# A change to a kernel

A Trainium2 kernel in raw Bass. Each change is traced through the code before it is run; then its result is given, and at the end why.

## The inputs

From the reference program:

~~~python
D_MODEL = 1024
BATCH = 1
SEQ = 512
DEPTH = 1
GRID_W = 64
CTX_LEN = 256
D_FF = 2816
MACARON_WEIGHT = 0.5
S5_WIDTH = 512
S5_GROUP = 16
S5_GROUPS = S5_WIDTH // S5_GROUP
S5_STATE = 64
GLA_HEADS = 4
GLA_DK = 64
GLA_DV = 128
GLA_KEY = GLA_HEADS * GLA_DK
GLA_VAL = GLA_HEADS * GLA_DV
GLA_GATE_RANK = 16
GLA_GATE_NORM = 16.0
GLA_CHUNK = 64
N_DIR = 2
N_BRANCH = 2
N_MOD = 9
RMS_EPS = 1e-6
D_IN = S5_WIDTH + 2 * GLA_KEY + 2 * GLA_VAL + N_DIR * GLA_GATE_RANK + N_BRANCH * D_MODEL
kernel_name = 'hybrid_s5_gla_macaron_dit_layer'
f32 = jnp.float32
~~~

The reference program's inputs, by name, type and shape:

~~~text
x: float32 [1, 512, 1024]
c: float32 [1, 1024]
ctx: float32 [1, 256, 1024]
c_ctx: float32 [1024]
ada_w: float32 [1, 1024, 9216]
ada_b: float32 [1, 9216]
ffn1_norm: float32 [1, 1024]
ffn1_w_gate: float32 [1, 1024, 2816]
ffn1_w_up: float32 [1, 1024, 2816]
ffn1_w_down: float32 [1, 2816, 1024]
mix_norm: float32 [1, 1024]
w_in: float32 [1, 1024, 4128]
s5_lambda_re: float32 [1, 2, 32, 64]
s5_lambda_im: float32 [1, 2, 32, 64]
s5_log_dt: float32 [1, 2, 32]
s5_b_re: float32 [1, 2, 32, 64, 16]
s5_b_im: float32 [1, 2, 32, 64, 16]
s5_c_re: float32 [1, 2, 32, 16, 64]
s5_c_im: float32 [1, 2, 32, 16, 64]
s5_d: float32 [1, 512]
s5_glu_w: float32 [1, 512, 512]
s5_glu_b: float32 [1, 512]
s5_out: float32 [1, 512, 1024]
gla_gate_up: float32 [1, 2, 16, 256]
gla_gate_b: float32 [1, 2, 256]
gla_norm: float32 [1, 512]
gla_out: float32 [1, 512, 1024]
w_o: float32 [1, 1024, 1024]
ffn2_norm: float32 [1, 1024]
ffn2_w_gate: float32 [1, 1024, 2816]
ffn2_w_up: float32 [1, 1024, 2816]
ffn2_w_down: float32 [1, 2816, 1024]
final_norm: float32 [1024]
~~~

## The kernel

This version passes the check below. Parts that the changes do not touch are left out, as marked.

~~~python
from contextlib import ExitStack
import math
import numpy as np
import concourse.bass as bass
from concourse import mybir
F32 = mybir.dt.float32
F32R = mybir.dt.float32r
I32 = mybir.dt.int32
ALU = mybir.AluOpType
ACT = mybir.ActivationFunctionType
AX = mybir.AxisListType
P = 128
D = 1024
KD = D // P
FF = 2816
NL, NC = 512, 256
NT = NL + NC
# ... lines 18 to 28 left out
RANK = 16
# ... lines 30 to 34 left out
SEG = 4
# ... lines 36 to 40 left out
class Seg:
    def __init__(self, jobs, tiles, side, late=False):
        self.jobs, self.step = jobs, 2 if side else 1
        self.down0 = 2 * tiles * self.step
        self.count = self.down0 + (2 * KD if late else KD)
    def gu(self, v):
        return self.jobs + v * self.step
    def side(self, v):
        return self.jobs + v * self.step + 1
    def down(self, k):
        return self.jobs + self.down0 + k
    def down_ctx(self, k):
        return self.jobs + self.down0 + KD + k
class Part:
    def __init__(self, reps, tiles, side, late, segs, units, jobs):
        self.reps, self.tiles, self.side, self.segs, self.units, self.jobs = reps, tiles, side, segs, units, jobs
        self.late = late
        self.useg = 2 * tiles + 4
        self.jseg = Seg(0, tiles, side, late).count
def _parts(spec):
    parts, segs, units, jobs = [], 0, 0, 0
    for reps, tiles, side, late in spec:
        p = Part(reps, tiles, side, late, segs, units, jobs)
        parts.append(p)
        segs, units, jobs = segs + reps, units + reps * p.useg, jobs + reps * p.jseg
# ... lines 66 to 83 left out
UNIT, JOB = {}, {}
# ... lines 85 to 105 left out
NADA = 9 * KD
# ... lines 107 to 124 left out
    for name, count, jobs in (("k", 2, JOB["k"]), ("q0", 1, JOB["q0"]), ("glr", 1, JOB["glr"]), ("q1", 1, JOB["q1"]), ("v", 4, JOB["v"]),
                              ("gb", 8, JOB["gb"]), ("ga", 8, JOB["ga"]), ("wo", 4, JOB["wo"])):
# ... lines 127 to 149 left out
def build(nc, a, out):
# ... lines 151 to 172 left out
    h_hi = place("h_hi", [P, KD, NT], F32R)
    h_lo = place("h_lo", [P, KD, NT], F32R)
# ... lines 175 to 179 left out
    mod = place("mod", [P, NADA, 2], F32)
    amul = place("amul", [P, 3, KD, 2], F32)
# ... lines 182 to 194 left out
    act_hi = place("act_hi", [P, SEG, NT], F32R)
    act_lo = place("act_lo", [P, SEG, NT], F32R)
    silu = place("silu", [P, 2, NT], F32)
    gu = place("gu", [P, 2, NT], F32)
# ... lines 199 to 222 left out
    glr = mix("glr", [2 * RANK, NT])
# ... lines 224 to 306 left out
    ps = nc.alloc_psum_tensor("ps", [P, 8, 512], F32)
    def lat(j):
        return ps[:, 2 * (j % 4), :]
    def ctx_(j):
        return ps[:, 2 * (j % 4) + 1, :]
# ... lines 312 to 315 left out
    def turned(c):
        return (lat, ctx_)[c % 2](MJ["yt", c // 2])
# ... lines 318 to 320 left out
        return lat(j)[:, c0:c0 + 2 * KD].rearrange("p (t v) -> p t v", v=2)
    def ada_vec(g, v):
        return ada_acc[:, v + ada_acc0(g), :]
    def ada_late(j):
# ... lines 325 to 336 stand in the diff
        return ctx_(JOB["glr"] + 1)[:, 0:NC]
    def rows_lat():
        return ctx_(JOB["q1"])[:, NC:NC + 4]
    def rows_ctx():
        return ctx_(JOB["q1"])[:, NC + 4:NC + 6]
    def rstd_lat():
        return ctx_(JOB["q0"])
    def rstd_ctx():
        return ctx_(JOB["q1"])[:, 0:NC]
    with ExitStack() as es:
        def sem(name):
            return es.enter_context(nc.semaphore(name))
        job_done = sem("job_done")
        slot_read = [sem(f"slot_read{s}") for s in range(4)]
        w_here = [sem(f"w_here{s}") for s in range(4)]
        w_split = sem("w_split")
# ... lines 353 to 372 left out
        act_hi_ok = sem("act_hi_ok")
        act_lo_ok = sem("act_lo_ok")
# ... lines 375 to 384 left out
        hb_hi_ok = sem("hb_hi_ok")
        hb_ok = sem("hb_ok")
# ... lines 387 to 393 left out
        xnc_ok = sem("xnc_ok")
        hc_hi_ok = sem("hc_hi_ok")
        hc_ok = sem("hc_ok")
# ... lines 397 to 402 stand in the diff
        slot_taken = sem("slot_taken")
        s5_act = sem("s5_act")
        s5_dve = sem("s5_dve")
# ... lines 406 to 446 left out
        block = es.enter_context(nc.Block())
        def wait_read(eng, j):
            if j >= 4:
                eng.wait_ge(slot_read[j % 4], j // 4)
        def was_read(eng, j):
            eng.wait_ge(slot_read[j % 4], j // 4 + 1)
        def is_done(eng, j):
            eng.wait_ge(job_done, j + 1)
# ... lines 455 to 462 left out
        def _(sp):
            def unit(n, src, view):
                s = n % 4 if isinstance(n, int) else None
                sp.wait_ge(w_split, n + 1)
# ... lines 467 to 496 left out
            def ffn(first, pre, parts, with_ada):
# ... lines 498 to 500 left out
                def seg(part, i):
                    tiles = part.tiles
                    u0 = first + part.units
# ... lines 504 to 507 left out
                    for v in range(2 * tiles):
# ... lines 509 to 511 left out
                        sp.wait_ge(w_split, n + (v + 1))
# ... lines 513 to 520 left out
                    for v in range(4):
# ... lines 522 to 525 left out
                        sp.wait_ge(w_split, n + (2 * tiles + v + 1))
# ... lines 527 to 559 left out
            sp.wait_ge(xn_ok, 2 * KD)
# ... lines 561 to 612 left out
            for t in range(4):
                for ready, c in ((out_low, slice(0, 512)), (out_high, slice(512, D))):
                    sp.wait_ge(ready, t + 1)
# ... lines 616 to 618 left out
        def _(pool):
            pool.sem_inc(w_split, 4)
# ... lines 621 to 627 left out
            def parts(s, cols, made):
                pool.tensor_scalar(w_hi[:, s, 0:cols], w_raw[:, s, 0:cols], 1.0, 1.0, ALU.mult, ALU.mult)\
                    .then_inc(hi_made, 1)
                pool.wait_ge(hi_made, made)
                pool.tensor_tensor(w_lo[:, s, 0:cols], w_raw[:, s, 0:cols], w_hi[:, s, 0:cols].bitcast(F32),
                                   ALU.subtract).then_inc(w_split, 1)
# ... lines 634 to 637 left out
            def ffn(units, jobs, parts_, fresh):
                def seg(part, i):
                    js = Seg(jobs + part.jobs, part.tiles, part.side)
                    for v in range(part.useg):
# ... lines 642 to 645 left out
                        else:
# ... lines 647 to 649 left out
                            pool.wait_ge(job_done, i * part.jseg + (user + 1))
# ... lines 651 to 657 left out
            while n < UNIT["ffn2"]:
                if n == UNIT["k"]:
                    pool.wait_ge(h_ok, KD + 3)
# ... lines 661 to 675 left out
        def _(pe):
            def split_mm(terms):
                last = None
                first = True
                for n, term in enumerate(terms):
# ... lines 681 to 688 left out
                    first = False
                return last
            def wv(s, k, c):
                return [w[:, s, 0:k * c].rearrange("p (k c) -> p k c", k=k) for w in (w_hi, w_lo)]
# ... lines 693 to 696 left out
            transpose(lat(JOB["vec"])[:, 0:P], vecs[:, :]).then_inc(job_done, 1)
            for k in range(KD):
# ... lines 699 to 704 left out
                last.then_inc(job_done, 1)
            def row_products(g):
# ... lines 707 to 713 left out
                last.then_inc(job_done, 1)
            def turn_row(g, count):
# ... lines 716 to 721 left out
                last.then_inc(job_done, count)
# ... lines 723 to 729 left out
            transpose(lat(j)[:, DG:2 * DG], lam_in[:, 1, :]).then_inc(job_done, 1)
# ... lines 731 to 736 left out
            last.then_inc(job_done, 1)
# ... lines 738 to 742 left out
            def s5_side(i, v, j):
# ... lines 744 to 761 left out
                last.then_inc(job_done, 1)
# ... lines 763 to 768 left out
            def ada_job(g, j):
                pe.wait_ge(acc_ok, ada_added(g, KD))
                wait_read(pe, j)
                ada_sums(ada_cols(j), g).then_inc(job_done, 1)
            def row_sums(j, n):
# ... lines 774 to 778 left out
                last.then_inc(job_done, 1)
            def norm_sum(j, n):
# ... lines 781 to 786 left out
                last.then_inc(job_done, 1)
# ... lines 788 to 793 left out
            def spread(o, tiles, made):
                pe.wait_ge(*made)
                for c, t in enumerate(tiles):
# ... lines 797 to 804 left out
            def half_spread(h):
                pe.wait_ge(rstd_half_ok[h], 1)
                for t in range(2):
                    last = pe.matmul(rstd_half(h)[:, P * t:P * t + P], root[:, 2 * h + t:2 * h + t + 1].to_broadcast([P, P]), ident[:, :],
                                     start=True, stop=True)
                last.then_inc(spread_half_ok[h], 1)
            def first_jobs(units, jobs):
                def part(v, k, c):
                    wh, wl = wv((units + v) % 4, KD, P)
                    for r, (st, h) in enumerate(((wl, h_hi), (wh, h_lo), (wh, h_hi))):
                        last = pe.matmul(lat(jobs + v)[:, c], st[:, k, :], h[:, k, c], start=(k == 0 and r == 0),
# ... lines 816 to 830 stand in the diff
                        half_spread(1)
                        pe.wait_ge(w_split, units + 7)
                        wait_read(pe, jobs + 2)
                    for k in range(KD):
                        part(2, k, c)
            def ffn(units, jobs, parts, n, norms, act_base):
                two = n == NT
                def seg(part, i):
                    tiles = part.tiles
                    u0 = units + part.units
                    un = i * part.useg + u0
                    js = Seg(jobs + part.jobs, tiles, part.side, part.late)
                    def slot_free(j):
                        pe.wait_ge(slot_read[j % 4], j // 4 + i * (part.jseg // 4))
                    joint = 2 if two and part.segs + i == 0 else 0
# ... lines 846 to 862 stand in the diff
                                first_jobs(un, js.jobs)
                            continue
                        s, j = (u0 + v) % 4, js.gu(v)
                        pe.wait_ge(w_split, un + (v + 5))
                        slot_free(j)
                        nth = part.segs + i
                        g = ada_summed(nth)
                        wh, wl = wv(s, KD, P)
                        terms = []
                        for k in range(KD):
                            if v == 0 and part.segs == 0:
                                terms.append((h_ok, KD * norms + k + 1))
                            if two:
                                mv = [(h_hi[:, k, 384 * q:384 * q + 384], h_lo[:, k, 384 * q:384 * q + 384],
                                       (lat, ctx_)[q](j)[:, 0:384]) for q in range(2)]
                            else:
                                mv = [(h_hi[:, k, 0:NL], h_lo[:, k, 0:NL], lat(j))]
                            terms.append((wh[:, k, :], wl[:, k, :], mv))
# ... lines 881 to 887 left out
                        last.then_inc(job_done, 1)
# ... lines 889 to 891 left out
                    def down_step(e, k):
                        v, q = e // 2, e % 2
                        j = js.down(e)
                        if k == 0:
                            if q == 0:
                                pe.wait_ge(w_split, un + (2 * tiles + v + 5))
                            slot_free(j)
                        wh, wl = wv((u0 + 2 * tiles + v) % 4, tiles, 256)
# ... lines 900 to 906 left out
                        if k == tiles - 1:
                            last.then_inc(job_done, 1)
                    def lat_step(e, k):
                        v, q = e // 2, e % 2
                        j = js.down(e)
                        if k == 0:
                            if q == 0:
                                pe.wait_ge(w_split, un + (2 * tiles + v + 5))
                            slot_free(j)
                        wh, wl = wv((u0 + 2 * tiles + v) % 4, tiles, 256)
                        c = slice(P * q, P * q + P)
                        for r, (st, mv) in enumerate(((wl, act_hi), (wh, act_lo), (wh, act_hi))):
                            last = pe.matmul(lat(j), st[:, k, c], mv[:, k, 0:NL], start=(k == 0 and r == 0),
                                             stop=(k == tiles - 1 and r == 2))
                        if k == tiles - 1:
                            last.then_inc(job_done, 1)
                    def ctx_step(e):
                        j = js.down_ctx(e)
                        slot_free(j)
                        wh, wl = wv((u0 + 2 * tiles + e // 2) % 4, tiles, 256)
                        c = slice(P * (e % 2), P * (e % 2) + P)
                        for k in range(tiles):
                            for r, (st, mv) in enumerate(((wl, act_hi), (wh, act_lo), (wh, act_hi))):
# ... lines 930 to 937 stand in the diff
                    for e in range(4, KD):
                        for k in range(tiles):
                            step(e, k)
                    if part.late:
# ... lines 942 to 945 left out
                        spread(rstd_lat(), range(4), (rstd_ok, 1))
# ... lines 947 to 953 left out
            def tall_terms(name, q, j, toks, c=P):
                n = UNIT[name] + q
                wh, wl = wv(n % 4, KD, c)
                terms = []
                for k in range(KD):
                    mv = [(h_hi[:, k, 0:NL], h_lo[:, k, 0:NL], lat(j)[0:c, :])]
                    if toks == NT:
                        mv.append((h_hi[:, k, NL:NT], h_lo[:, k, NL:NT], ctx_(j)[0:c, 0:NC]))
                    terms.append((wh[:, k, :], wl[:, k, :], mv))
                return terms
            def tall_job(name, q, j, toks, c=P):
                pe.wait_ge(w_split, UNIT[name] + q + 5)
                wait_read(pe, j)
                split_mm(tall_terms(name, q, j, toks, c)).then_inc(job_done, 1)
            def wide_job(name, j, cols, rows):
# ... lines 969 to 971 left out
                for k in range(KD):
                    s = (n + k // 2) % 4
                    if k % 2 == 0:
                        terms.append((w_split, n + k // 2 + 5))
                    mv = [(w_hi[:, s, 512 * (k % 2):512 * (k % 2) + 512], w_lo[:, s, 512 * (k % 2):512 * (k % 2) + 512],
# ... lines 977 to 982 stand in the diff
                    for r, (st, h) in enumerate(((wl, h_hi), (wh, h_lo), (wh, h_hi))):
                        last = pe.matmul(lat(j)[0:c, :], st[:, k, :], h[:, k, 0:NL], start=(k == 0 and r == 0),
                                         stop=(k == KD - 1 and r == 2))
                return last
            def contexts(name, q, j, c):
                wh, wl = wv((UNIT[name] + q) % 4, KD, c)
                for k in range(KD):
                    pe.wait_ge(hc_ok, k + 1)
                    for r, (st, h) in enumerate(((wl, h_hi), (wh, h_lo), (wh, h_hi))):
# ... lines 992 to 1006 stand in the diff
            latents("k", 0, JOB["k"], P, 0, KD)
            spread(rstd_ctx(), range(4, 6), (rstdc_ok, 1))
            pe.wait_ge(w_split, UNIT["k"] + 6)
            wait_read(pe, JOB["k"] + 1)
            latents("k", 1, JOB["k"] + 1, P, 0, KD)
            contexts("glr", 0, JOB["glr"], 2 * RANK)
            for q in range(2):
                contexts("k", q, JOB["k"] + q, P)
            def gate_logits(p):
# ... lines 1016 to 1018 left out
                for q in range(2):
                    last = pe.matmul((lat, ctx_)[q](j)[:, 0:384], gate_up[:, d, P * ti:P * ti + P],
                                     glr[:, 384 * q:384 * q + 384], start=True, stop=True)
                last.then_inc(job_done, 1)
            pe.wait_ge(small_in, 16 * (SMALL + 2))
            was_read(pe, JOB["glr"])
# ... lines 1025 to 1031 left out
            for t in range(6):
# ... lines 1033 to 1036 left out
                last.then_inc(job_done, 1)
            def turn_keys(p):
# ... lines 1039 to 1044 left out
                last.then_inc(job_done, 1)
            def scores(p):
# ... lines 1047 to 1053 left out
                last.then_inc(job_done, 1)
            def key_values(p):
# ... lines 1056 to 1058 left out
                for half in range(2):
# ... lines 1060 to 1070 left out
                    last.then_inc(job_done, 1)
            def readout(p):
                ti = p // 2
                pe.wait_ge(s_ok, p + 1)
                for t in range(4):
# ... lines 1076 to 1090 left out
                    last.then_inc(job_done, 1)
# ... lines 1092 to 1104 left out
            def turn_u(b, j):
# ... lines 1106 to 1112 left out
                last.then_inc(job_done, 1)
            def state_inputs(b, j):
# ... lines 1115 to 1125 left out
                last.then_inc(job_done, 1)
            def turn_o(c, j):
# ... lines 1128 to 1131 left out
                last.then_inc(job_done, 1)
# ... lines 1133 to 1145 left out
            def outputs(b):
# ... lines 1147 to 1157 left out
                last.then_inc(job_done, 1)
            def turn_y(p):
# ... lines 1160 to 1164 left out
                for c in (2 * p, 2 * p + 1):
                    for t in range(CH):
                        last = transpose(turned(c)[:, LCH * t:LCH * t + LCH], y_tok[:, t, P * c:P * c + P])
                    last.then_inc(*((turned_ok, 1) if c % 2 == 0 else (job_done, 1)))
            def out_product(name, i, j, yh, yl, ready=None):
                n = merge_unit(name, i)
                pe.wait_ge(w_split, n + 5)
                wait_read(pe, j)
                wh, wl = wv(n % 4, 4, 256)
# ... lines 1174 to 1179 left out
                split_mm(terms).then_inc(job_done, 1)
# ... lines 1181 to 1194 left out
            def out_job(q, j, c):
                n = UNIT["wo"] + q
                pe.wait_ge(w_split, n + 5)
                wait_read(pe, j)
                wh, wl = wv(n % 4, KD, P)
# ... lines 1200 to 1204 left out
                split_mm(terms).then_inc(job_done, 1)
# ... lines 1206 to 1221 left out
            for t in range(4):
# ... lines 1223 to 1228 left out
                last.then_inc(job_done, 1)
        @block.scalar
        def _(act):
            own = [0]
            def link(ins):
                own[0] += 1
                ins.then_inc(act_own, 1)
# ... lines 1236 to 1263 left out
            for v, row in enumerate((104, 112)):
                ins = act.activation(cs[:, :, v], vt[:, row:row + 8], ACT.Silu)
            ins.then_inc(silu_c, 1)
# ... lines 1267 to 1269 left out
            act.activation(root[:, :], root[:, :], ACT.Sqrt, bias=eps[:, :], scale=1.0 / D).then_inc(root_ok, 1)
# ... lines 1271 to 1279 left out
            def s5_trig():
# ... lines 1281 to 1284 left out
                act.activation(s5t[:, 11, :], s5t[:, 10, :], ACT.Sin, bias=halfpi[:, :], scale=-1.0).then_inc(s5_act, 1)
# ... lines 1286 to 1300 left out
            def norm(q, j, n):
# ... lines 1302 to 1316 left out
                for k in range(KD):
                    act.wait_ge(xn_ok, KD * q + k + 1)
                    act.activation(h_hi[:, k, 0:n], gu[:, k % 2, 0:n], ACT.Identity, bias=mod[:, 24 * q + k, 0:1])\
                        .then_inc(h_hi_ok, 1)
# ... lines 1321 to 1324 left out
            def ffn(jobs, parts, n, act_base):
                def seg(part, i):
                    js = Seg(jobs + part.jobs, part.tiles, part.side)
                    g = ADA_START + part.segs + i
                    for f in range(part.tiles):
# ... lines 1330 to 1333 left out
                        act.wait_ge(job_done, (jg + 1) + i * part.jseg)
# ... lines 1335 to 1338 left out
                        if part.side:
                            j = js.side(2 * f)
                            act.wait_ge(job_done, (j + 1) + i * part.jseg)
                            s5_side(i, f, j)
                            s5_out(i, f, (slot_read[j % 4], (j // 4 + 1) + i * (part.jseg // 4)))
                        dst, src = act_hi[:, f, 0:n], lat(ju)
                        if n == NT:
                            dst, src = dst.rearrange("p (b c) -> p b c", b=2), both(ju, 384)
                        act.wait_ge(gu_ok, i * SEG + (act_base + part.segs * SEG + f + 1))
                        act.activation(dst, src, ACT.Copy).then_inc(act_hi_ok, 1)
                        if n == NT and part.segs == 0 and f == 0:
# ... lines 1350 to 1357 left out
                    for i in range(part.reps):
                        seg(part, i)
            act.wait_ge(xn_ok, KD)
            act.wait_ge(shift_ok, 1)
# ... lines 1362 to 1367 stand in the diff
            act.activation(oms[:, 0:1], eps[:, :], ACT.Sqrt)
            for k in range(KD):
                was_read(act, JOB["norm1"] - 2 * KD + k)
                if k >= 2:
# ... lines 1372 to 1375 left out
            act.activation(root[:, 0:4], rows_lat(), ACT.Sqrt, bias=eps[:, :], scale=1.0 / D).then_inc(root_lat, 1)
# ... lines 1377 to 1380 left out
                act.activation(silu[:, k % 2, NL:NT], x[:, k, NL:NT], ACT.Square).then_inc(sqc_ok, 1)
            act.wait_ge(cols_ok, 2)
            ctx_square(0)
# ... lines 1384 to 1390 stand in the diff
            act.wait_ge(rows_done, 2)
            act.activation(root[:, 4:6], rows_ctx(), ACT.Sqrt, bias=eps[:, :], scale=1.0 / D).then_inc(root_ctx, 1)
            def w_major(t):
# ... lines 1394 to 1396 left out
            def evac_tokens(j, dst, n, rows, scale=1.0):
                is_done(act, j)
                ins = act.activation(w_major(dst[:, 0:NL]), row_major(lat(j)[0:rows, :]), ACT.Copy, scale=scale)
                if n == NT:
                    ins = act.activation(dst[:, NL:NT], ctx_(j)[0:rows, 0:NC], ACT.Copy)
                ins.then_inc(slot_read[j % 4], 1)
            for q in range(2):
                evac_tokens(JOB[f"q{q}"], qt[:, q, :], NL, P, DK ** -0.5)
            for k in range(KD):
                act.wait_ge(xnc_ok, k + 1)
                act.activation(h_hi[:, k, NL:NT], gu[:, k % 2, NL:NT], ACT.Identity, bias=mod[:, 24 + k, 1:2])\
# ... lines 1408 to 1410 left out
            for d in range(2):
                act.dma_start(gate_up[RANK * d:RANK * d + RANK, d, :], a["gla_gate_up"][0, d]).then_inc(small_in, 16)
# ... lines 1413 to 1415 left out
            def softplus(p):
# ... lines 1417 to 1420 left out
                link(act.activation(g[:, :].rearrange("p (b c) -> p b c", b=2), both(GJ["z", p], 384), ACT.Abs,
                                    bias=vt[:, 124 + 2 * (p % 2) + p // 2:125 + 2 * (p % 2) + p // 2]))
                link(act.activation(g[:, :], g[:, :], ACT.Exp, scale=-1.0))
                act.activation(g[:, :], g[:, :], ACT.Ln, bias=ones[:, 0:1]).then_inc(z_a, 1)
# ... lines 1425 to 1495 left out
            for name, b, j in CHUNK_JOBS:
# ... lines 1497 to 1499 left out
                if name == "ut":
                    act.activation(ut[:, 4 * b:4 * b + 4, :], lat(j)[:, 0:4 * NCH].rearrange("p (g c) -> p g c", g=4),
                                   ACT.Copy).then_inc(slot_read[j % 4], 1)
                    if b == 3:
                        act.wait_ge(o_rs, 1)
                        act.activation(oms[:, :], oms[:, :], ACT.Sqrt, bias=eps[:, :], scale=1.0 / DV).then_inc(o_rs, 1)
# ... lines 1506 to 1541 left out
            for c in range(4):
                j = MJ["glu", c]
                is_done(act, j)
                act.activation(lat(j), lat(j), ACT.Sigmoid, bias=vt[:, 120 + c:121 + c]).then_inc(glu_sig, 1)
# ... lines 1546 to 1551 left out
            def wo_square(k):
# ... lines 1553 to 1555 left out
                c = slice(0, NL) if k < 4 else HALF[0]
# ... lines 1557 to 1562 left out
            def root_half(h):
                act.wait_ge(rows_half_ok[h], 1)
                act.activation(root[:, 2 * h:2 * h + 2], rows_half(h), ACT.Sqrt, bias=eps[:, :], scale=1.0 / D)\
                    .then_inc(root_half_ok[h], 1)
# ... lines 1567 to 1573 stand in the diff
                wo_square(k)
            root_half(0)
            act.wait_ge(cols_ok, 3)
            wo_square_b(0)
            wo_square_b(1)
            for k in range(KD):
# ... lines 1580 to 1582 left out
                elif k == 4:
# ... lines 1584 to 1587 left out
            ffn(JOB["ffn2"], PARTS2, NL, FF // P)
            norm(3, JOB["norm3"], NL)
            act.wait_ge(rows_ok, 1)
            for t in range(4):
                j = JOB["out"] + t
                is_done(act, j)
                act.activation(out_sb[:, t, 0:512], ctx_(j), ACT.Copy, scale=root[:, t:t + 1]).then_inc(out_low, 1)
        @block.vector
        def _(dve):
            own = [0]
            def link(ins):
                own[0] += 1
                ins.then_inc(dve_own, 1)
                dve.wait_ge(dve_own, own[0])
            TT, TS, STT = dve.tensor_tensor, dve.tensor_scalar, dve.scalar_tensor_tensor
# ... lines 1603 to 1665 left out
            def s5_link(i, ins):
                s5_n[0] += 1
                ins.then_inc(s5_own, 1)
# ... lines 1669 to 1720 left out
            def ada_add(g, k):
# ... lines 1722 to 1724 left out
                for v in range(ada_vecs(g)):
# ... lines 1726 to 1728 left out
                    else:
                        dve.wait_ge(acc_ok, ada_added(g, k - 1) + v + 1)
                        STT(acc, tile, cs[:, k, v:v + 1], acc, ALU.mult, ALU.add).then_inc(acc_ok, 1)
# ... lines 1732 to 1753 left out
            def norm(q, n):
# ... lines 1755 to 1757 left out
                def xn(k):
                    if k >= 2:
                        dve.wait_ge(h_ok, KD * q + k - 1)
                    for c, v in parts:
                        ins = STT(gu[:, k % 2, c], x[:, k, c], amul[:, q, k, v:v + 1], rstd(j, c), ALU.mult, ALU.mult)
                    ins.then_inc(xn_ok, 1)
                    if k == KD - 1:
                        dve.wait_ge(xn_ok, KD * q + KD)
# ... lines 1766 to 1768 left out
                for k in range(KD):
                    if k + 1 < KD:
                        xn(k + 1)
                    dve.wait_ge(xn_ok, KD * q + k + 1)
                    dve.wait_ge(h_hi_ok, KD * q + k + 1)
                    for c, v in parts:
                        ins = STT(h_lo[:, k, c], gu[:, k % 2, c], mod[:, 24 * q + k, v:v + 1],
                                  h_hi[:, k, c].bitcast(F32), ALU.add, ALU.subtract)
                    ins.then_inc(h_ok, 1)
            def ffn(jobs, parts, n, q, act_base):
                def seg(part, i):
                    tiles = part.tiles
                    js = Seg(jobs + part.jobs, tiles, part.side, part.late)
                    a0 = act_base + part.segs * SEG
                    s5_n[0] = 0
                    def done(j):
                        dve.wait_ge(job_done, (j + 1) + i * part.jseg)
# ... lines 1786 to 1790 left out
                    for f_ in range(tiles):
# ... lines 1792 to 1810 left out
                        STT(up, up, 0.5, sl, ALU.mult, ALU.mult).then_inc(gu_ok, 1)
                        dve.wait_ge(gu_ok, i * SEG + (a0 + f_ + 1))
                        dve.wait_ge(act_hi_ok, i * SEG + (a0 + f_ + 1))
                        TT(lo, up, hi.bitcast(F32), ALU.subtract).then_inc(act_lo_ok, 1)
                        dve.wait_ge(act_lo_ok, i * SEG + (a0 + f_ + 1))
# ... lines 1816 to 1834 left out
                    for k in range(KD):
# ... lines 1836 to 1840 left out
                        ins = STT(x[:, k, 0:NL], lat(j), mod[:, g, 0:1], x[:, k, 0:NL], ALU.mult, ALU.add)
                        if n == NT:
                            ins = STT(x[:, k, NL:NT], ctx_(j)[:, 0:NC], mod[:, g, 1:2], x[:, k, NL:NT],
                                      ALU.mult, ALU.add)
                        ins.then_inc(slot_read[j % 4], 1)
# ... lines 1846 to 1859 left out
            def late_down(js):
                def token(k, c, v, j):
                    is_done(dve, j)
                    STT(x[:, k, c], lat(j)[:, 0:c.stop - c.start], mod[:, 16 + k, v:v + 1], x[:, k, c], ALU.mult, ALU.add)\
                        .then_inc(slot_read[j % 4], 1)
                scale_cols(1, 80)
                for k in range(KD):
                    token(k, slice(0, NL), 0, js.down(k))
# ... lines 1868 to 1870 left out
                for k in range(4):
                    token(k, slice(NL, NT), 1, js.down_ctx(k))
                dve.wait_ge(root_lat, 1)
                dve.reciprocal(root[:, 0:4], root[:, 0:4]).then_inc(rstd_ok, 1)
                token(4, slice(NL, NT), 1, js.down_ctx(4))
                dve.wait_ge(spread_done, 1)
                dve.wait_ge(cols_ok, 2)
                mixer_scaled(0)
# ... lines 1879 to 1886 stand in the diff
                    dve.tensor_copy(part, sq).then_inc(done, 1)
                else:
                    dve.wait_ge(done, k)
                    TT(part if k + 1 < KD else whole, part, sq, ALU.add).then_inc(done, 1)
            def lat_add(k):
                square_sum(k, ssq_lat(), ssq[:, 0:NL], silu[:, k % 2, 0:NL], sq_ok, ssq_ok)
            def ctx_add(k):
                square_sum(k, ssq_ctx(), ssq[:, NL:NT], silu[:, k % 2, NL:NT], sqc_ok, ssqc_ok)
# ... lines 1895 to 1908 stand in the diff
                    mixer_low(k)
                ctx_add(KD - 1)
                dve.wait_ge(root_ctx, 1)
                dve.reciprocal(root[:, 4:6], root[:, 4:6]).then_inc(rstdc_ok, 1)
                c = slice(NL, NT)
                dve.wait_ge(spread_done, 2)
                def xn_ctx(k):
                    if k >= 2:
                        dve.wait_ge(hc_ok, k - 1)
                    STT(gu[:, k % 2, c], x[:, k, c], amul[:, 1, k, 1:2], rstd_ctx(), ALU.mult, ALU.mult).then_inc(xnc_ok, 1)
                xn_ctx(0)
                for k in range(KD):
# ... lines 1921 to 1924 left out
                    STT(h_lo[:, k, c], gu[:, k % 2, c], mod[:, 24 + k, 1:2], h_hi[:, k, c].bitcast(F32),
                        ALU.add, ALU.subtract).then_inc(hc_ok, 1)
            def scaled_tile(k, j):
                for c, v in ((slice(0, NL), 0), (slice(NL, NT), 1)):
                    rs = lat(j) if v == 0 else ctx_(j)[:, 0:NC]
                    ins = STT(scaled[:, k, c], x[:, k, c], amul[:, 0, k, v:v + 1], rs, ALU.mult, ALU.mult)
                ins.then_inc(xn_ok, 1)
# ... lines 1932 to 1948 left out
            dve.wait_ge(xn_ok, KD)
# ... lines 1950 to 1952 left out
            dve.tensor_copy(ada_row[:, 0, 512:D], ctx_(j)[0:2, :]).then_inc(row_half_ok, 1)
# ... lines 1954 to 1956 left out
            j = JOB["col0"]
            is_done(dve, j)
            ada_bias(ada_cols(j), 0).then_inc(shift_ok, 1)
# ... lines 1960 to 1967 stand in the diff
            for k in range(5):
                ada_add(ADA_START, k)
            s5_angle()
# ... lines 1971 to 1996 left out
            def masked(p):
                d, j = p % 2, GJ["sc", p]
                is_done(dve, j)
                for hp in range(2):
                    ins = dve.copy_predicated(at_sb[:, d, hp, :, :],
                                              tri[:, d, :].unsqueeze(1).to_broadcast([P, 4, P]).bitcast(I32),
                                              (lat, ctx_)[hp](j).rearrange("p (t c) -> p t c", t=4))
                ins.then_inc(slot_read[j % 4], 1)
# ... lines 2005 to 2084 left out
            def advance(cur, prev, k, shape):
# ... lines 2086 to 2088 left out
                def part(c, r):
                    v = scan_part(c, shape)[r]
                    if len(shape) == 3:
                        v = v.rearrange("p (a b) g -> p a b g", a=shape[0])
                    return v
# ... lines 2094 to 2098 left out
                TT(part(1, slice(*low)), rows(prev, high), rows(c_im, high), ALU.mult).then_inc(scan_step, 1)
                TT(part(1, slice(*high)), rows(prev, low), rows(c_im, low), ALU.mult).then_inc(scan_step, 1)
# ... lines 2101 to 2206 left out
                dve.reciprocal(r, r).then_inc(rstd_half_ok[h], 1)
            def xn_half(h, k):
                c, made, low = HALF[h], (xn_ok, xnb_ok)[h], ((h_ok, 2 * KD), (hb_ok, 0))[h]
                if k == 0:
# ... lines 2211 to 2222 stand in the diff
                if k:
                    sum_a(k - 1)
                for e in ((0, 1), (2, 3), (4, 5), (6, 7), (), (), (), ())[k]:
                    ada_add(ADA_MIX, e)
# ... lines 2227 to 2283 left out
~~~

## The check

Each version is built for the chip and then run in the instruction-level simulator with its race detector on. The run must end, and the outputs must be finite and agree with the reference within bounds. A version can fail by a data race, a semaphore race, a deadlock, NaN or inf, wrong values, a read of memory that it has not written, or a refusal by the build. The simulator fills memory that was never written with NaN and refuses most reads of bytes that still belong to an earlier tile.

## Change 1, to the kernel above

~~~diff
--- before.py
+++ after.py
@@ -325,12 +325,16 @@
         return ctx_(j)[:, 0:2 * KD].rearrange("p (t v) -> p t v", v=2)
     ADA_COL = 384
     HALF = [slice(0, NL // 2), slice(NL // 2, NL)]
+    def scaled_half(h, k):
+        return ctx_(JOB["ffn2"] + 1 + k % 2)[:, 0:NL // 2]
+    def scaled_lat(k):
+        return gu[:, 1, 0:NL] if k % 2 else ctx_(JOB["glr"])
     def rows_half(h):
-        return ctx_(JOB["ffn2"] + 2)[:, 2 * h:2 * h + 2]
+        return ctx_(JOB["ffn2"] + 2 + h)[:, 0:2]
     def ssq_half(c):
         return ctx_(JOB["ffn2"] + 3)[:, c]
     def rstd_half(h):
-        return ctx_(JOB["ffn2"] + h)[:, 0:NL // 2]
+        return ctx_(JOB["ffn2"] + 3)[:, NL // 2:NL] if h else ctx_(JOB["ffn2"])[:, 0:NL // 2]
     def ssq_lat():
         return ctx_(JOB["glr"])
     def ssq_ctx():
@@ -397,6 +401,7 @@
         xn_ok = sem("xn_ok")
         h_hi_ok = sem("h_hi_ok")
         h_ok = sem("h_ok")
+        h_first_ok = sem("h_first_ok")
         dve_own = sem("dve_own")
         act_own = sem("act_own")
         pool_own = sem("pool_own")
@@ -816,15 +821,31 @@
                                          stop=(k == KD - 1 and r == 2))
                     if k == KD - 1 and c is HALF[1]:
                         last.then_inc(job_done, 1)
+                def block(v, k, c, by_low, h, first=False, ends=False):
+                    st = wv((units + v) % 4, KD, P)[by_low]
+                    return pe.matmul(lat(jobs + v)[:, c], st[:, k, :], h[:, k, c], start=first, stop=ends)
                 for h, c in enumerate(HALF):
-                    ready = (h_ok, 2 * KD) if h == 0 else (hb_ok, 0)
-                    for k in range(KD):
-                        pe.wait_ge(ready[0], ready[1] + k + 1)
-                        for v in range(2):
-                            if k == 0 and h == 0:
-                                pe.wait_ge(w_split, units + v + 5)
-                                wait_read(pe, jobs + v)
-                            part(v, k, c)
+                    for k in range(KD + 1):
+                        if k < KD:
+                            if h == 0:
+                                pe.wait_ge(h_hi_ok, 2 * KD + k + 1)
+                            else:
+                                pe.wait_ge(hb_hi_ok, k + 1)
+                            for v in range(2):
+                                if k == 0 and h == 0:
+                                    pe.wait_ge(w_split, units + v + 5)
+                                    wait_read(pe, jobs + v)
+                                block(v, k, c, 1, h_hi, first=k == 0)
+                                block(v, k, c, 0, h_hi)
+                        if k:
+                            if h == 0:
+                                pe.wait_ge(h_ok, 2 * KD + k)
+                            else:
+                                pe.wait_ge(hb_ok, k)
+                            for v in range(2):
+                                last = block(v, k - 1, c, 0, h_lo, ends=k == KD)
+                                if k == KD and h == 1:
+                                    last.then_inc(job_done, 1)
                         if h == 0 and k == 6:
                             half_rows(1, (ssqb_ok, 4))
                     if h == 0:
@@ -846,17 +867,27 @@
                     for v in range(joint):
                         pe.wait_ge(w_split, un + (v + 5))
                         slot_free(js.gu(v))
-                    for k in range(KD if joint else 0):
-                        pe.wait_ge(h_ok, KD * norms + k + 1)
-                        for v in range(joint):
-                            wh, wl = wv((u0 + v) % 4, KD, P)
-                            for r, (st, h) in enumerate(((wl, h_hi), (wh, h_lo), (wh, h_hi))):
+                    def joint_block(v, k, q, by_low, h, first=False, ends=False):
+                        st = wv((u0 + v) % 4, KD, P)[by_low]
+                        return pe.matmul((lat, ctx_)[q](js.gu(v))[:, 0:384], st[:, k, :],
+                                         h[:, k, 384 * q:384 * q + 384], start=first, stop=ends)
+                    for k in range(KD + 1 if joint else 0):
+                        if k < KD:
+                            for q in range(2):
+                                if k == 0 and q == 0:
+                                    pe.wait_ge(h_first_ok, 1)
+                                elif k or q:
+                                    pe.wait_ge(h_hi_ok, k + 1)
+                                for v in range(joint):
+                                    joint_block(v, k, q, 1, h_hi, first=k == 0)
+                                    joint_block(v, k, q, 0, h_hi)
+                        if k:
+                            pe.wait_ge(h_ok, k)
+                            for v in range(joint):
                                 for q in range(2):
-                                    last = pe.matmul((lat, ctx_)[q](js.gu(v))[:, 0:384], st[:, k, :],
-                                                     h[:, k, 384 * q:384 * q + 384], start=(k == 0 and r == 0),
-                                                     stop=(k == KD - 1 and r == 2))
-                            if k == KD - 1:
-                                last.then_inc(job_done, 1)
+                                    last = joint_block(v, k - 1, q, 0, h_lo, ends=k == KD)
+                                if k == KD:
+                                    last.then_inc(job_done, 1)
                     for v in range(joint, 2 * tiles):
                         if not two and part.segs + i == 0 and v < 3:
                             if v == 0:
@@ -930,8 +961,23 @@
                                 last = pe.matmul(lat(j)[:, 0:NC], st[:, k, c], mv[:, k, NL:NT], start=(k == 0 and r == 0),
                                                  stop=(k == tiles - 1 and r == 2))
                         last.then_inc(job_done, 1)
+                    def lat_last(by_low, mv):
+                        k = tiles - 1
+                        for e in range(4):
+                            st = wv((u0 + 2 * tiles + e // 2) % 4, tiles, 256)[by_low]
+                            last = pe.matmul(lat(js.down(e)), st[:, k, P * (e % 2):P * (e % 2) + P], mv[:, k, 0:NL],
+                                             start=False, stop=mv is act_lo)
+                            if mv is act_lo:
+                                last.then_inc(job_done, 1)
                     step = lat_step if part.late else down_step
                     for k in range(tiles):
+                        if part.late and k == tiles - 1:
+                            pe.wait_ge(act_hi_ok, i * SEG + (act_base + part.segs * SEG + k + 1))
+                            lat_last(1, act_hi)
+                            lat_last(0, act_hi)
+                            pe.wait_ge(act_lo_ok, i * SEG + (act_base + part.segs * SEG + k + 1))
+                            lat_last(0, act_lo)
+                            continue
                         pe.wait_ge(act_lo_ok, i * SEG + (act_base + part.segs * SEG + k + 1))
                         for e in range(4):
                             step(e, k)
@@ -977,6 +1023,9 @@
                            lat(j)[0:rows, :])]
                     terms.append((cols(h_hi, k), cols(h_lo, k), mv))
                 split_mm(terms).then_inc(job_done, 1)
+            def latent(name, c, k, by_low, h, first=False, ends=False):
+                st = wv(UNIT[name] % 4, KD, c)[by_low]
+                return pe.matmul(lat(JOB[name])[0:c, :], st[:, k, :], h[:, k, 0:NL], start=first, stop=ends)
             def latents(name, q, j, c, k0, k1):
                 wh, wl = wv((UNIT[name] + q) % 4, KD, c)
                 for k in range(k0, k1):
@@ -992,15 +1041,22 @@
                         last = pe.matmul(ctx_(j)[0:c, 0:NC], st[:, k, :], h[:, k, NL:NT], start=(k == 0 and r == 0),
                                          stop=(k == KD - 1 and r == 2))
                 last.then_inc(job_done, 1)
-            for name in ("q0", "q1", "glr"):
-                pe.wait_ge(w_split, UNIT[name] + 5)
-                wait_read(pe, JOB[name])
-            for k in range(KD):
-                pe.wait_ge(h_ok, KD + k + 1)
-                for name in ("q0", "q1", "glr"):
-                    last = latents(name, 0, JOB[name], 2 * RANK if name == "glr" else P, k, k + 1)
-                    if k == KD - 1 and name != "glr":
-                        last.then_inc(job_done, 1)
+            firsts = (("q0", P), ("q1", P), ("glr", 2 * RANK))
+            for k in range(KD + 1):
+                if k < KD:
+                    pe.wait_ge(h_hi_ok, KD + k + 1)
+                    for name, c in firsts:
+                        if k == 0:
+                            pe.wait_ge(w_split, UNIT[name] + 5)
+                            wait_read(pe, JOB[name])
+                        latent(name, c, k, 1, h_hi, first=k == 0)
+                        latent(name, c, k, 0, h_hi)
+                if k:
+                    pe.wait_ge(h_ok, KD + k)
+                    for name, c in firsts:
+                        last = latent(name, c, k - 1, 0, h_lo, ends=k == KD)
+                        if k == KD and name != "glr":
+                            last.then_inc(job_done, 1)
             pe.wait_ge(w_split, UNIT["k"] + 5)
             wait_read(pe, JOB["k"])
             sum_rows(rows_ctx(), range(4, 6), (ssqc_ok, KD))
@@ -1362,6 +1418,8 @@
             for k in range(KD):
                 for c, v in ((slice(0, NL), 0), (slice(NL, NT), 1)):
                     ins = act.activation(h_hi[:, k, c], scaled[:, k, c], ACT.Identity, bias=mod[:, k, v:v + 1])
+                    if k == 0 and v == 0:
+                        ins.then_inc(h_first_ok, 1)
                 ins.then_inc(h_hi_ok, 1)
             act.activation(s5t[:, 1, :], s5t[:, 0, :], ACT.Exp).then_inc(s5_act, 1)
             ffn(JOB["ffn1"], PARTS1, NT, 0)
@@ -1384,7 +1442,7 @@
             ctx_square(1)
             for k in range(KD):
                 act.wait_ge(xn_ok, KD + k + 1)
-                act.activation(h_hi[:, k, 0:NL], gu[:, k % 2, 0:NL], ACT.Identity, bias=mod[:, 24 + k, 0:1])\
+                act.activation(h_hi[:, k, 0:NL], scaled_lat(k), ACT.Identity, bias=mod[:, 24 + k, 0:1])\
                     .then_inc(h_hi_ok, 1)
                 if 0 < k < KD - 1:
                     ctx_square(k + 1)
@@ -1567,7 +1625,7 @@
             def hi_half(h, k):
                 c = HALF[h]
                 act.wait_ge((xn_ok, xnb_ok)[h], (2 * KD, 0)[h] + k + 1)
-                act.activation(h_hi[:, k, c], gu[:, k % 2, c], ACT.Identity, bias=mod[:, 48 + k, 0:1])\
+                act.activation(h_hi[:, k, c], scaled_half(h, k), ACT.Identity, bias=mod[:, 48 + k, 0:1])\
                     .then_inc((h_hi_ok, hb_hi_ok)[h], 1)
             act.activation(oms[:, 0:1], eps[:, :], ACT.Sqrt)
             for k in range(KD):
@@ -1879,8 +1937,11 @@
                 mixer_scaled(1)
                 token(5, slice(NL, NT), 1, js.down_ctx(5))
                 mixer_low(0)
-                for k in range(6, KD):
-                    token(k, slice(NL, NT), 1, js.down_ctx(k))
+                token(6, slice(NL, NT), 1, js.down_ctx(6))
+                mixer_low(1)
+                mixer_scaled(2)
+                token(7, slice(NL, NT), 1, js.down_ctx(7))
+                ctx_add(0)
             def square_sum(k, part, whole, sq, made, done):
                 dve.wait_ge(made, k + 1)
                 if k == 0:
@@ -1895,14 +1956,14 @@
             def mixer_scaled(k):
                 if k >= 2:
                     dve.wait_ge(h_ok, KD + k - 1)
-                STT(gu[:, k % 2, 0:NL], x[:, k, 0:NL], amul[:, 1, k, 0:1], rstd_lat(), ALU.mult, ALU.mult).then_inc(xn_ok, 1)
+                STT(scaled_lat(k), x[:, k, 0:NL], amul[:, 1, k, 0:1], rstd_lat(), ALU.mult, ALU.mult).then_inc(xn_ok, 1)
             def mixer_low(k):
                 dve.wait_ge(xn_ok, KD + k + 1)
                 dve.wait_ge(h_hi_ok, KD + k + 1)
-                STT(h_lo[:, k, 0:NL], gu[:, k % 2, 0:NL], mod[:, 24 + k, 0:1], h_hi[:, k, 0:NL].bitcast(F32),
+                STT(h_lo[:, k, 0:NL], scaled_lat(k), mod[:, 24 + k, 0:1], h_hi[:, k, 0:NL].bitcast(F32),
                     ALU.add, ALU.subtract).then_inc(h_ok, 1)
             def norm_mixer():
-                for k in range(1, KD):
+                for k in range(2, KD):
                     if k + 1 < KD:
                         mixer_scaled(k + 1)
                     ctx_add(k - 1)
@@ -1960,8 +2021,11 @@
             dve.wait_ge(shift_ok, 1)
             dve.sem_inc(slot_read[j % 4], 1)
             for k in range(KD):
-                dve.wait_ge(h_hi_ok, k + 1)
+                if k == 0:
+                    dve.wait_ge(h_first_ok, 1)
                 for c, v in ((slice(0, NL), 0), (slice(NL, NT), 1)):
+                    if k or v:
+                        dve.wait_ge(h_hi_ok, k + 1)
                     ins = STT(h_lo[:, k, c], scaled[:, k, c], mod[:, k, v:v + 1], h_hi[:, k, c].bitcast(F32),
                               ALU.add, ALU.subtract)
                 ins.then_inc(h_ok, 1)
@@ -2211,12 +2275,14 @@
                     dve.wait_ge(spread_half_ok[h], 1)
                 if k >= 2:
                     dve.wait_ge(low[0], low[1] + k - 1)
-                STT(gu[:, k % 2, c], x[:, k, c], amul[:, 2, k, 0:1], rstd_half(h), ALU.mult, ALU.mult).then_inc(made, 1)
+                elif h:
+                    dve.wait_ge(h_ok, 3 * KD - 1 + k)
+                STT(scaled_half(h, k), x[:, k, c], amul[:, 2, k, 0:1], rstd_half(h), ALU.mult, ALU.mult).then_inc(made, 1)
             def low_half(h, k):
                 c, done = HALF[h], ((xn_ok, h_hi_ok, 2 * KD), (xnb_ok, hb_hi_ok, 0))[h]
                 dve.wait_ge(done[0], done[2] + k + 1)
                 dve.wait_ge(done[1], done[2] + k + 1)
-                STT(h_lo[:, k, c], gu[:, k % 2, c], mod[:, 48 + k, 0:1], h_hi[:, k, c].bitcast(F32),
+                STT(h_lo[:, k, c], scaled_half(h, k), mod[:, 48 + k, 0:1], h_hi[:, k, c].bitcast(F32),
                     ALU.add, ALU.subtract).then_inc((h_ok, hb_ok)[h], 1)
             for k in range(KD):
                 wo_add(k)
~~~

### Trace

1. Hunks in order:
   - Views: `scaled_half` (ctx banks ffn2+1/+2, columns 0:256), `scaled_lat` (ctx bank of glr, or `gu[:,1]`). `rows_half(1)` moves to ctx ffn2+3 columns 0:2, `rstd_half(1)` to ffn2+3 columns 256:512.
   - Semaphore `h_first_ok` is new.
   - PE `first_jobs`: low-weight and high-weight products with `h_hi` come first, the `h_lo` product one k later.
   - PE joint jobs of ffn1: the same split, with `h_first_ok`.
   - PE late part: `lat_last` for the final tile.
   - PE q0/q1/glr: the same split, through `latent`.
   - ACT: one `h_first_ok` increment. Its mixer and half norms read the new views.
   - DVE `late_down`: tokens 6 and 7 interleaved with `mixer_low(1)`, `mixer_scaled(2)`, `ctx_add(0)`. `norm_mixer` starts at 2.
   - DVE first-norm waits, and the `xn_half`/`low_half` views with one extra wait.

2. Joint jobs. `wv` returns `[w_hi, w_lo]`, so `by_low=1` is `w_lo`. Per k the terms are lo·hi and hi·hi, then hi·lo at k+1: the same three products as before. k=0 gives `first=True` on the `w_lo` block for each of four banks (lat/ctx times v=0,1), so each bank gets one start. k=8 runs only the `h_lo` part for index 7, with stop on both q, and `job_done` once for v=0 and then v=1. The count and order are unchanged.

3. Does PE read `h_hi` too early at k=0, q=0? It reads columns 0:384. `h_first_ok` is attached to the ACT instruction that writes columns 0:512. For q=1 (384:768), `elif k or q` waits `h_hi_ok >= 1`, raised by the context write. Covered. At k=1, `h_hi_ok >= 2` precedes both q. `h_ok >= k` precedes `h_lo[k-1]`. The old target used `KD*norms`; this is the first norm, with `h_hi_ok` running 1 to 8 from ACT's loop.

4. DVE first norm: k=0, v=0 waits `h_first_ok` and reads 0:512. v=1 waits `h_hi_ok >= 1`. k=7 waits 8 before both. Nothing clears or re-increments `h_first_ok` in the printed lines, so no other increment can satisfy these waits.

5. `lat_last`. For tile `tiles-1` it waits `act_hi_ok` with the same index form as `act_lo_ok`, and ACT increments that per tile. It uses `start=False`, which needs an earlier step to have opened the bank and waited for weights and slot. That is `lat_step(e,0)`, which exists if tiles >= 2. FF/P is 22 and SEG is 4, so segments of 4 leave a remainder of 2. The exact spec is left out, but these numbers point to 2 or 4. The last pass stops and increments for e=0..3 in order. `ctx_step` and steps e>=4 come after the `act_lo_ok` wait in PE order.

6. q0/q1/glr. Mixer latent increments of `h_hi_ok` go 9..16, so `KD+k+1` is right. `h_ok` at k is `KD+k`. Weight and slot waits occur at k=0, before the first use of each name. `job_done` goes to q0 then q1, and glr still gets its increment in `contexts`. One start is issued per lat bank.

7. `scaled_lat` even k sits in ctx(glr), as does `ssq_lat`. Is the sum still live? `mixer_scaled(0)` follows the rstd spread, which follows the row sums, which follow the last `lat_add`, whose final result goes to `whole` in SBUF. It is dead. The job increments give order q0, q1, glr, k, k+1, so `rstd_lat` (q0), `rows_ctx`/`rstd_ctx` (q1), scaled (glr) and `ssq_ctx` (glr+1) lie in four banks. Engine collisions: DVE writes glr, and ACT reads it after `xn_ok`. DVE's next access is `mixer_low(0)`, after `h_hi_ok`, and `mixer_scaled(1)` writes `gu`. `mixer_scaled(2)` waits `h_ok >= 9`, which is `mixer_low(0)`. `contexts("glr")` writes this bank on PE only after PE has waited `h_ok >= 16`, so `scaled_lat(6)` is finished.

8. Operand legality. DVE STT has x and amul from SBUF and rstd from PSUM, with an fp32 PSUM output. In the low step the PSUM scaled value pairs with SBUF `h_hi`. That is one PSUM tensor input each, which the Trainium skill's PSUM page allows, with a 4-byte write. ACT reads PSUM and writes SBUF.

9. Reordered DVE. Trips: scaled 0, scaled 1, token 5, low 0, token 6, low 1, scaled 2, token 7, ctx_add 0; then k=2: scaled 3 (`h_ok >= 10`, low 1 done), ctx_add 1, low 2. k=7: ctx_add 6, low 7, then ctx_add 7. Each index occurs once. Deadlock with ACT? ACT does squares 0 and 1, hi 0, hi 1, square 2, hi 2, square 3. low 1 needs hi 1, which needs scaled 1 and squares 0 and 1, whose tokens are earlier. If square 2 reuses silu slot 0 it needs ctx_add 0, which waits only for square 0. hi 6 needs scaled 6 (issued at k=5), and square 7 follows it. No cycle. PE still produces down_ctx 7 without needing low 1: its norm products come after that segment.

10. `first_jobs`, h=0: `h_hi_ok` 17..24 and `h_ok` 17..24; h=1 uses `hb_hi_ok`, `hb_ok`. The second start in a lat bank clears bits of a half already complete, because the k=8 trip of h=0 precedes it. `job_done` comes only at h=1, v=0 then 1. Job 2's `part` is unchanged. The local name `block` stays inside `first_jobs`.

11. Half banks. `rows_half(0)` shares ffn2+2 with scaled odd k, but ACT's root read precedes reciprocal, spread and `xn_half(0,*)`. `half_rows(1)` now writes ffn2+3. It waits `ssqb_ok >= 4`, the same wait that guards the finished second-half sum, and DVE's scaled traffic is in +1/+2. ACT reads it, and `half_spread(1)` overwrites 256:512 only after `rstd_half_ok[1]`. `rstd_half(0)` stays in bank ffn2, separate from the scaled banks.

12. Halves now share the scaled columns. `xn_half(1,0)` reuses the bank of (0,6): the new wait is 3*8-1+0 = 23, which is low (0,6). `xn_half(1,1)` waits 24, which is low (0,7). k>=2 waits `hb_ok`. Could the wait on 23 or 24 block before its own producer is issued? The DVE loop is left out, but `half_spread(1)` on PE already follows the `h_ok` 24 wait, and `xn_half(1,0)` waits on `spread_half_ok[1]`. In the passing kernel, then, `low_half(0,7)` must already come earlier. No deadlock.

13. Earlier occupants of ctx ffn2+1 are in left-out lines. `xn_half(0,0)` comes after the modulation columns and the rstd chain, but their bank use cannot be read here.

14. Forecast: no fault follows from the printed lines. The riskiest access is `xn_half(1,k)` overwriting the PSUM columns of the first half, closed by `dve.wait_ge(h_ok, 3 * KD - 1 + k)`. The remaining doubt is an unseen user of bank ffn2+1. The version should pass.

Verdict before the run: it passes the check (chance of passing: 82 in 100).

### Result

The version passed the check.

## Why change 1 passed

A near version failed with a data race:

~~~text
PsumBankConflict: PSUM bank conflict (core 0): DVE READ(ps) and the earlier Activation READ(ps) both use PSUM bank 5, partitions 0-31, and nothing orders them: the earlier instruction is Activation instruction #430 and engine DVE is only synchronized with Activation instructions through #429.
Prior Instruction I-10973 : ACT Activation wait:S[xn_ok]>=17 out=[dt.float32r@h_hi_52_set:[[6144, 128], [1, 256]]] in=[dt.float32@ps_set+2816:[[4096, 128], [1, 256]], dt.float32@mod_58_set+96:[[144, 128], [1, 1]], 1, 0] func=ActivationFunctionType.Identity  update:S[h_hi_ok]++1
[cut]
~~~

From that version to this one:

~~~diff
--- before.py
+++ after.py
@@ -327,13 +327,13 @@
     HALF = [slice(0, NL // 2), slice(NL // 2, NL)]
     def scaled_half(h, k):
-        return ctx_(JOB["ffn2"] + k % 2)[:, NL // 2:NL]
+        return ctx_(JOB["ffn2"] + 1 + k % 2)[:, 0:NL // 2]
     def scaled_lat(k):
         return gu[:, 1, 0:NL] if k % 2 else ctx_(JOB["glr"])
     def rows_half(h):
-        return ctx_(JOB["ffn2"] + 2)[:, 2 * h:2 * h + 2]
+        return ctx_(JOB["ffn2"] + 2 + h)[:, 0:2]
     def ssq_half(c):
         return ctx_(JOB["ffn2"] + 3)[:, c]
     def rstd_half(h):
-        return ctx_(JOB["ffn2"] + h)[:, 0:NL // 2]
+        return ctx_(JOB["ffn2"] + 3)[:, NL // 2:NL] if h else ctx_(JOB["ffn2"])[:, 0:NL // 2]
     def ssq_lat():
         return ctx_(JOB["glr"])
~~~

The place most likely to break is the half norm. `xn_half(0, k+1)` on DVE reads `rstd_half(0)` while ACT's `hi_half(0, k)` may still be reading `scaled_half(0, k)`.

In the near version `scaled_half` was `ctx_(JOB["ffn2"] + k % 2)[:, NL // 2:NL]`. The ACT read at `ps_set+2816` is 5 x 512 + 256, so bank 5, column 256. Its wait `xn_ok>=17` marks h=0, k=0. `rstd_half(0)` is columns 0:256 of the same ctx bank. The DVE read is likely `xn_half(0, 1)`, which has no wait on `h_hi_ok`. The columns are disjoint and both accesses are reads.

The deciding rule is in the message and in the Trainium skill's PSUM page: two engines on one bank and quadrant need an order, reads against reads included.

Here `ctx_(JOB["ffn2"] + 1 + k % 2)` puts scaled values in banks 7 and 1, while `rstd_half(0)` stays in 5 and `rstd_half(1)` is in 3. DVE's next write takes the other scaled bank, and `low[1] + k - 1` orders reuse within a half. `rows_half(1)` moved from bank 1 to 3, away from odd scaled values. That it would collide if left in bank 1 is not run.

On a chip. No chip run of this version is shown, and a pass in the simulator leaves that open.

The trace in hindsight. The forecast was right. Step 11 decided it: "`rstd_half(0)` stays in bank ffn2, separate from the scaled banks". It never named the danger, an ACT read beside a DVE read.

Step 14 is false in its "closed by `dve.wait_ge(h_ok, 3 * KD - 1 + k)`" for `xn_half(1,k)`. That `elif` covers k=0 and 1 only, values 23 and 24; k>=2 uses `hb_ok`, as step 12 says. PE also reaches `half_spread(1)` only after `h_ok` 24.

Step 5 inferred 2 or 4 tiles, and step 13 left the earlier users of ffn2+1 open, both on left-out lines. The pass shows that neither causes a fault in the simulator; it does not print the tile count.

To carry over. When an operand moves from SBUF into PSUM, map every view to its bank number and check each pair of engines that can touch one bank together, including two reads of disjoint columns.
